# A change to a kernel

A Trainium2 kernel in Tile for eight cores. Each change is traced through the code before it is run; then its result is given, and at the end why.

## The inputs

From the reference program:

~~~python
D_MODEL = 2048
BATCH = 1
SEQ = 256
DEPTH = 1
N_MIXERS = 3
CHUNK = 128
A_WIDTH = D_MODEL
A_HEADS = 8
A_HEAD_DIM = A_WIDTH // A_HEADS
B_WIDTH = D_MODEL
B_GROUPS = 4
B_GROUP_DIM = B_WIDTH // B_GROUPS
POOL_WINDOWS = (2, 4, 8, 16)
C_WIDTH = D_MODEL
CONV_WIDTH = 31
N_EXPERTS = 16
N_GROUPS = 4
EXPERTS_PER_GROUP = N_EXPERTS // N_GROUPS
TOP_K = 2
D_EXPERT = D_MODEL // 2
EXPERT_BLOCK = 128
RMS_EPS = 1e-6
LN_EPS = 1e-5
kernel_name = 'hybrid_gmlp_pool_conformer_grouped_moe'
_drawn_inputs = setup_float32
def setup_float32(seed: int = 0) -> dict:
    key = jax.random.key(0)
    ks = iter(jax.random.split(key, 32))
    nrm = lambda shape, scale: jax.random.normal(next(ks), shape, jnp.float32) * scale
    na, nb, nc = (len(range(m, DEPTH, N_MIXERS)) for m in range(N_MIXERS))
    out_scale = (2.0 * DEPTH) ** -0.5
    return {
        'x': nrm((BATCH, SEQ, D_MODEL), 1.0),
        'norm_mix_g': 1.0 + nrm((DEPTH, D_MODEL), 0.05),
        'norm_ffn_g': 1.0 + nrm((DEPTH, D_MODEL), 0.05),
        'final_g': 1.0 + nrm((D_MODEL,), 0.05),
        'a_w_in': nrm((na, D_MODEL, 2 * A_WIDTH), D_MODEL ** -0.5),
        'a_v_gain': 1.0 + nrm((na, A_WIDTH), 0.05),
        'a_w_s': nrm((na, A_HEADS, CHUNK, CHUNK), 0.5 * CHUNK ** -0.5),
        'a_b_s': 1.0 + nrm((na, A_HEADS, CHUNK), 0.1),
        'a_w_out': nrm((na, A_WIDTH, D_MODEL), A_WIDTH ** -0.5 * out_scale),
        'b_w_in': nrm((nb, D_MODEL, B_WIDTH), D_MODEL ** -0.5),
        'b_w_grp': nrm((nb, B_GROUPS, B_GROUP_DIM, B_GROUP_DIM), B_GROUP_DIM ** -0.5),
        'b_b_grp': nrm((nb, B_GROUPS, B_GROUP_DIM), 0.02),
        'b_scale': 1.0 + nrm((nb, B_WIDTH), 0.1),
        'b_w_out': nrm((nb, B_WIDTH, D_MODEL), B_WIDTH ** -0.5 * out_scale),
        'c_w_in': nrm((nc, D_MODEL, 2 * C_WIDTH), D_MODEL ** -0.5),
        'c_dw_w': nrm((nc, CONV_WIDTH, C_WIDTH), CONV_WIDTH ** -0.5),
        'c_dw_b': nrm((nc, C_WIDTH), 0.02),
        'c_ln_g': 1.0 + nrm((nc, C_WIDTH), 0.05),
        'c_ln_b': nrm((nc, C_WIDTH), 0.02),
        'c_w_out': nrm((nc, C_WIDTH, D_MODEL), C_WIDTH ** -0.5 * out_scale),
        'router_w': nrm((D_MODEL, N_EXPERTS), D_MODEL ** -0.5),
        'router_b': nrm((N_EXPERTS,), 0.01),
        'moe_w_gate': nrm((DEPTH, N_EXPERTS, D_MODEL, D_EXPERT), D_MODEL ** -0.5),
        'moe_w_up': nrm((DEPTH, N_EXPERTS, D_MODEL, D_EXPERT), D_MODEL ** -0.5),
        'moe_w_down': nrm((DEPTH, N_EXPERTS, D_EXPERT, D_MODEL), D_EXPERT ** -0.5 * out_scale),
    }
def setup_float32(seed=0):
    import zlib
    import numpy as np
    out = dict(_drawn_inputs(seed))
    spreads = {}
    factors = {}
    for name, (base, spread) in spreads.items():
        noise = np.random.default_rng([zlib.crc32(name.encode()), seed]).standard_normal(out[name].shape)
        drawn = base * np.exp(spread * noise) if base else spread * noise
        out[name] = __import__('jax').numpy.asarray(drawn.astype(out[name].dtype))
    for name, factor in factors.items():
        out[name] = (out[name] * factor).astype(out[name].dtype)
    return out
def setup_inputs():
    return {k: jnp.asarray(v).astype(jnp.bfloat16) for k, v in setup_float32(0).items()}
~~~

## The kernel

This version passes the check below. Lines that stand in the diff are not repeated here, as marked.

~~~python
import concourse.bass as bass
import concourse.tile as tile
from concourse import mybir
F32 = mybir.dt.float32
BF = mybir.dt.bfloat16
ALU = mybir.AluOpType
ACTF = mybir.ActivationFunctionType
AX = mybir.AxisListType
ALL = ("core_a", "core_b", "hbm")
# ... lines 10 to 15 stand in the diff
        "a_w_s": (None, ALL, None, None),
        "a_b_s": (None, ALL, None),
        "a_v_gain": (None, ALL),
        "router_w": (ALL, None),
        "moe_w_gate": (None, ALL, None, None),
        "moe_w_up": (None, ALL, None, None),
        "moe_w_down": (None, ALL, None, None),
    }
def kernel(tc, ins, outs):
    nc = tc.nc
# ... lines 26 to 31 stand in the diff
            return sb.tile(shape, dt, name=name)
        def big(shape, name):
# ... lines 34 to 89 stand in the diff
            onesf = tl([128, 128], F32, "onesf")
# ... lines 91 to 167 stand in the diff
            wsS = tl([128, 2, 128], BF, "wsS")
# ... lines 169 to 268 stand in the diff
                pg = pst("mm", [128, 2, 2 * W], F32, 4)
                for q in range(2):
# ... lines 271 to 292 stand in the diff
                    pg = pst("mm", [128, 2, W], F32, 4)
                    pu = pst("mm", [128, 2, W], F32, 4)
                    for q in range(2):
                        for pp, nm in ((pg, "g"), (pu, "u")):
# ... lines 297 to 345 stand in the diff
~~~

## The check

Each version is built for the chip and then run in the instruction-level simulator with its race detector on. The run must end, and the outputs must be finite and agree with the reference within bounds. A version can fail by a data race, a semaphore race, a deadlock, NaN or inf, wrong values, a read of memory that it has not written, or a refusal by the build. The simulator fills memory that was never written with NaN and refuses most reads of bytes that still belong to an earlier tile. Tile gives a tile its slot at its first write; tiles of one tag take their slots in the order in which the code first writes them, while other ready work may be reordered; a deadlock over slots is found when the kernel is built.

## Change 1, to the kernel above

~~~diff
--- before.py
+++ after.py
@@ -10,6 +10,7 @@
 GROUPS = [list(range(8))]
 W = 96
 EPS = 1e-6
+BLOCKS = [(0, 512), (512, 512), (1024, 512), (1536, 256), (1792, 256)]
 def input_shard_spec():
     return {
         "a_w_out": (None, None, ALL),
@@ -26,6 +27,7 @@
     V, A, P, T, S = nc.vector, nc.scalar, nc.gpsimd, nc.tensor, nc.sync
     x = ins["x"][0]
     out = outs[0]
+    NB = len(BLOCKS)
     with tc.sbuf_pool(name="sb", bufs=1) as sb, tc.sbuf_pool(name="wr", bufs=15) as wr, \
             tc.psum_pool(name="ps", bufs=1) as ps:
         def tl(shape, dt, name):
@@ -34,56 +36,42 @@
             return wr.tile(shape, BF, name=name, tag="wpiece")
         def pst(tag, shape, dt=F32, bufs=2):
             return ps.tile(shape, dt, name=tag, tag=tag, bufs=bufs)
-        bufs_out = {}
         ssq_all = tl([128, 8, 2], F32, "ssq_all")
         gall = tl([128, 8, 2, 256], BF, "gall")
         rall = tl([128, 8, 34], F32, "rall")
         hall = tl([128, 2, 8, 256], BF, "hall")
-        a2a = [tl([128, 8, 128], BF, f"a2a{j}") for j in range(4)]
-        fall = tl([128, 8, 2, 4, 64], BF, "fall")
-        fssq = tl([128, 8, 2], F32, "fssq")
+        a2a = [tl([128, 8, 2, w // 8], BF, f"a2a{j}") for j, (_, w) in enumerate(BLOCKS)]
+        fall = [tl([128, 8, 2 * (w // 8)], BF, f"fall{j}") for j, (_, w) in enumerate(BLOCKS[:-1])]
+        fall.append(tl([128, 8, BLOCKS[-1][1] // 8 + 2], F32, "falln"))
         with tc.collective(
             replica_groups=GROUPS,
-            shared_outs=[ssq_all[:], gall[:], rall[:], hall[:], *[t[:] for t in a2a], fall[:], fssq[:]],
-            sems=10,
+            shared_outs=[ssq_all[:], gall[:], rall[:], hall[:], *[t[:] for t in a2a], *[t[:] for t in fall]],
+            sems=4 + 2 * NB,
         ) as cc:
             sems = list(cc.sems)
             def bcast(dst, src, dst_full, **kw):
                 s = sems.pop()
                 n = cc.remote_dma_broadcast_einops(dst, src, remote_sem=s, **kw)
                 cc.wait_inc(s, n, acquire=[dst_full])
+            A.preload_act_table(ACTF.Gelu_apprx_tanh)
+            cst = tl([36, 128], BF, "cst")
+            V.memset(cst[:], 0.0)
             xt = big([128, 2, 2048], "xt")
-            for c in range(2):
-                S.dma_start(out=xt[:, c, :], in_=x[c * 128:(c + 1) * 128, :])
+            S.dma_start(out=xt[:, 0, :], in_=x[0:128, :])
+            A.dma_start(out=cst[0:16, :], in_=ins["norm_mix_g"][0].rearrange("(k p) -> k p", p=128))
+            S.dma_start(out=xt[:, 1, :], in_=x[128:256, :])
             pid = S.partition_id()
             wv = big([128, 16, 256], "wv")
             wu = big([128, 16, 256], "wu")
             wo = big([128, 16, 256], "wo")
             w_in = ins["a_w_in"][0]
-            S.dma_start(out=wv[:], in_=w_in[:, bass.ds(pid * 256 + 2048, 256)].rearrange("(k p) f -> p k f", p=128))
+            for h in range(2):
+                S.dma_start(out=wv[:, h * 8:h * 8 + 8, :], in_=w_in[h * 1024:(h + 1) * 1024, bass.ds(pid * 256 + 2048, 256)].rearrange("(k p) f -> p k f", p=128))
             S.dma_start(out=wu[:], in_=w_in[:, bass.ds(pid * 256, 256)].rearrange("(k p) f -> p k f", p=128))
             S.dma_start(out=wo[:], in_=ins["a_w_out"][0].rearrange("(k p) f -> p k f", p=128))
             xs = tl([128, 2, 256], BF, "xs")
             S.dma_start(out=xs[:], in_=x[:, bass.ds(pid * 256, 256)].rearrange("(c p) f -> p c f", p=128))
-            gmix = tl([128, 16], BF, "gmix")
-            gffn = tl([128, 16], BF, "gffn")
-            gffn_c = tl([128, 2], BF, "gffn_c")
-            ws = tl([128, 128], BF, "ws")
-            bsb = tl([128, 128], BF, "bsb")
-            gain = tl([128, 2], BF, "gain")
-            rw = tl([128, 2, 16], BF, "rw")
-            rb = tl([128, 16], BF, "rb")
-            gfin = tl([128, 4, 64], BF, "gfin")
-            with nc.allow_non_contiguous_dma(reason="small vectors"):
-                A.dma_start(out=gmix[:], in_=ins["norm_mix_g"][0].rearrange("(k p) -> p k", p=128))
-                A.dma_start(out=ws[:], in_=ins["a_w_s"][0, 0])
-                A.dma_start(out=bsb[:], in_=ins["a_b_s"][0].partition_broadcast(128) if False else ins["a_b_s"][0, 0:1, :].to_broadcast([128, 128]))
-                A.dma_start(out=gain[:], in_=ins["a_v_gain"][0].rearrange("(k p) -> p k", p=128))
-                A.dma_start(out=rw[:], in_=ins["router_w"][:, :].rearrange("(k p) f -> p k f", p=128))
-                A.dma_start(out=rb[:], in_=ins["router_b"][:].unsqueeze(0).to_broadcast([128, 16]))
-                A.dma_start(out=gffn[:], in_=ins["norm_ffn_g"][0].rearrange("(k p) -> p k", p=128))
-                S.dma_start(out=gffn_c[:], in_=ins["norm_ffn_g"][0, bass.ds(pid * 256, 256)].rearrange("(k p) -> p k", p=128))
-                S.dma_start(out=gfin[:], in_=ins["final_g"][:].rearrange("(j s f) -> s j f", j=4, s=8)[bass.ds(pid, 1)].to_broadcast([128, 4, 64]))
+            S.dma_start(out=cst[34:36, :], in_=ins["norm_ffn_g"][0, bass.ds(pid * 256, 256)].rearrange("(k p) -> k p", p=128))
             ident = tl([128, 128], BF, "ident")
             identf = tl([128, 128], F32, "identf")
             ones = tl([128, 128], BF, "ones")
@@ -91,77 +79,126 @@
             ustrict = tl([128, 128], BF, "ustrict")
             tmask = tl([128, 128], F32, "tmask")
             iota = tl([128, 128], F32, "iota")
-            lm4 = tl([128, 4, 4], F32, "lm4")
+            iotar = tl([128, 128], F32, "iotar")
+            ntl4 = tl([128, 4, 4], F32, "ntl4")
             nhalf = tl([128, 2], F32, "nhalf")
-            V.memset(nhalf[:], -0.5)
             V.memset(onesf[:], 1.0)
             V.memset(ones[:], 1.0)
+            V.memset(nhalf[:], -0.5)
+            vpid = V.partition_id()
             P.affine_select(out=identf[:], in_=onesf[:], pattern=[[1, 128]], compare_op=ALU.is_equal, fill=0.0, base=0, channel_multiplier=-1)
             V.tensor_copy(ident[:], identf[:])
+            bsb = tl([128, 128], BF, "bsb")
+            ws = tl([128, 128], BF, "ws")
+            gainb = tl([128, 256], BF, "gainb")
+            rw = tl([128, 2, 16], BF, "rw")
+            rb = tl([128, 16], BF, "rb")
+            gfin = tl([128, 256], BF, "gfin")
+            P.dma_start(out=cst[16:32, :], in_=ins["norm_ffn_g"][0].rearrange("(k p) -> k p", p=128))
+            P.dma_start(out=ws[:], in_=ins["a_w_s"][0, 0])
+            P.dma_start(out=gainb[:], in_=ins["a_v_gain"][0:1, :].to_broadcast([128, 256]))
+            bs1 = tl([1, 128], BF, "bs1")
+            P.dma_start(out=bs1[:], in_=ins["a_b_s"][0, 0:1, :])
+            P.dma_start(out=rw[:], in_=ins["router_w"][:, :].rearrange("(k p) f -> p k f", p=128))
+            P.dma_start(out=rb[:], in_=ins["router_b"][:].unsqueeze(0).to_broadcast([128, 16]))
             P.affine_select(out=tmask[:], in_=onesf[:], pattern=[[1, 128]], compare_op=ALU.is_ge, fill=0.0, base=0, channel_multiplier=-1)
             P.affine_select(out=ustrict[:], in_=ones[:], pattern=[[1, 128]], compare_op=ALU.is_gt, fill=0.0, base=0, channel_multiplier=-1)
-            P.affine_select(out=lm4[:], in_=onesf[:, 0:16].rearrange("p (e j) -> p e j", e=4), pattern=[[1, 4], [-1, 4]], compare_op=ALU.is_gt, fill=0.0, base=0, channel_multiplier=0)
             P.iota(iota[:], pattern=[[1, 128]], base=0, channel_multiplier=0, allow_small_or_imprecise_dtypes=True)
-            rwg = tl([128, 2, 16], F32, "rwg")
-            V.tensor_tensor(out=rwg[:], in0=rw[:], in1=gffn_c[:].unsqueeze(2).to_broadcast([128, 2, 16]), op=ALU.mult)
-            wsT = tl([128, 128], F32, "wsT")
-            tp = pst("tp", [128, 128], BF)
-            T.transpose(tp[:], ws[:], ident[:])
-            V.tensor_tensor(out=wsT[:], in0=tp[:], in1=tmask[:], op=ALU.mult)
-            gate, up, down = ins["moe_w_gate"][0], ins["moe_w_up"][0], ins["moe_w_down"][0]
-            yT = big([128, 16, 256], "yT")
-            y = big([128, 2, 2048], "y")
-            pieces = []
-            tiles = {}
+            P.iota(iotar[:], pattern=[[-1, 128]], base=127, channel_multiplier=0, allow_small_or_imprecise_dtypes=True)
+            V.memset(ntl4[:], 0.0)
+            for e in range(1, 4):
+                V.memset(ntl4[:, e, 0:e], -1e-30)
+            hid = [tl([128, 8, 128], BF, f"hid{e}") for e in range(2)]
             for e in range(2):
-                for b in range(4):
-                    for nm, src in (("g", gate), ("u", up)):
-                        pieces.append(((nm, e, b), src[e, :, b * 256:(b + 1) * 256].rearrange("(k p) f -> p k f", p=128), [128, 16, 256]))
-            for j in range(4):
-                for e in range(2):
-                    pieces.append((("d", e, j), down[e, :, j * 512:(j + 1) * 512].rearrange("(m p) f -> p m f", p=128), [128, 8, 512]))
+                P.memset(hid[e][:], 0.0)
+            gall_t = tl([128, 36], F32, "gvecs")
+            tpg = pst("tp", [128, 16], BF)
+            T.transpose(tpg[:], cst[0:16, :], ident[0:16, 0:16])
+            V.tensor_copy(gall_t[:, 0:16], tpg[:])
+            gmix = gall_t[:, 0:16]
+            gffn = gall_t[:, 16:32]
             def rstd_of(ssum, name, n):
                 var = tl([128, n], F32, name + "_v")
                 r = tl([128, n], F32, name)
                 V.tensor_scalar(out=var[:], in0=ssum, scalar1=1.0 / 2048, scalar2=EPS, op0=ALU.mult, op1=ALU.add)
                 P.tensor_tensor(out=r[:], in0=var[:], in1=nhalf[:, 0:n], op=ALU.pow)
                 return r
+            yT = big([128, 16, 256], "yT")
             ssx = tl([128, 2], F32, "ssx")
             sc0 = tl([128, 2048], BF, "sc0")
-            for c in range(2):
-                A.activation(out=sc0[:], in_=xt[:, c, :], func=ACTF.Square, accum_out=ssx[:, c:c + 1])
-                r = rstd_of(ssx[:, c:c + 1], f"rx{c}", 1)
-                V.tensor_scalar(out=y[:, c, :], in0=xt[:, c, :], scalar1=r[:], scalar2=None, op0=ALU.mult)
+            sc3 = tl([128, 2048], BF, "sc3")
+            for c in range(2):
                 for k4 in range(4):
                     tp = pst("tp", [128, 4, 128], BF)
                     for q in range(4):
                         k = k4 * 4 + q
-                        T.transpose(tp[:, q, :], y[:, c, k * 128:(k + 1) * 128], ident[:])
-                    V.tensor_tensor(out=yT[:, k4 * 4:k4 * 4 + 4, c * 128:(c + 1) * 128], in0=tp[:],
-                                    in1=gmix[:, k4 * 4:k4 * 4 + 4].unsqueeze(2).to_broadcast([128, 4, 128]), op=ALU.mult)
+                        T.transpose(tp[:, q, :], xt[:, c, k * 128:(k + 1) * 128], ident[:])
+                    if k4 % 2 == 0:
+                        V.tensor_tensor(out=yT[:, k4 * 4:k4 * 4 + 4, c * 128:(c + 1) * 128], in0=tp[:],
+                                        in1=gmix[:, k4 * 4:k4 * 4 + 4].unsqueeze(2).to_broadcast([128, 4, 128]), op=ALU.mult)
+                    else:
+                        for q in range(4):
+                            k = k4 * 4 + q
+                            A.activation(out=yT[:, k, c * 128:(c + 1) * 128], in_=tp[:, q, :], func=ACTF.Copy, scale=gmix[:, k:k + 1])
+            A.activation(out=sc0[:], in_=xt[:, 0, :], func=ACTF.Square, accum_out=ssx[:, 0:1])
+            V.scalar_tensor_tensor(out=sc3[:], in0=xt[:, 1, :], scalar=1.0, in1=xt[:, 1, :], op0=ALU.mult, op1=ALU.mult, accum_out=ssx[:, 1:2])
+            rx = rstd_of(ssx[:], "rx", 2)
+            gate, up, down = ins["moe_w_gate"][0], ins["moe_w_up"][0], ins["moe_w_down"][0]
+            tiles = {}
             prev = []
-            for key, src, shp in pieces:
-                t = wr.tile(shp, BF, name="wpiece", tag="wpiece")
-                d = S.dma_start(out=t[:], in_=src)
-                if len(prev) >= 2:
-                    tc.add_manual_dep(d.ins, prev[-2].ins.name, mybir.DependencyInfo(mybir.DependencyClass.Sync, mybir.DependencyReason.DATA), reason="pace")
+            def load(dst, src):
+                d = S.dma_start(out=dst, in_=src)
+                if len(prev) >= 3:
+                    tc.add_manual_dep(d.ins, prev[-3].ins.name, mybir.DependencyInfo(mybir.DependencyClass.Sync, mybir.DependencyReason.DATA), reason="pace")
                 prev.append(d)
-                tiles[key] = t
+            for e in range(2):
+                for b in range(4):
+                    for nm, src in (("g", gate), ("u", up)):
+                        t = big([128, 16, 256], "wpiece")
+                        for h in range(2):
+                            load(t[:, h * 8:h * 8 + 8, :], src[e, h * 1024:(h + 1) * 1024, b * 256:(b + 1) * 256].rearrange("(k p) f -> p k f", p=128))
+                        tiles[(nm, e, b)] = t
+            for j, (c0, w) in enumerate(BLOCKS):
+                for e in range(2):
+                    t = big([128, 8, w], "wpiece")
+                    n = w // 256
+                    for h in range(n):
+                        load(t[:, h * 8 // n:(h + 1) * 8 // n, :], down[e, h * 1024 // n:(h + 1) * 1024 // n, c0:c0 + w].rearrange("(m p) f -> p m f", p=128))
+                    tiles[("d", e, j)] = t
             vg = tl([128, 2, 256], BF, "vg")
+            vgg = tl([128, 2, 256], BF, "vgg")
             ssv = tl([128, 2], F32, "ssv")
             for c in range(2):
                 pv = pst("mm", [128, 512], F32, 4)
                 for k in range(16):
                     T.matmul(pv[:, 0:256], yT[:, k, c * 128:(c + 1) * 128], wv[:, k, :], start=(k == 0), stop=(k == 15))
-                A.activation(out=vg[:, c, :], in_=pv[:, 0:256], func=ACTF.Gelu_apprx_tanh)
-                A.activation(out=sc0[:, 0:256], in_=vg[:, c, :], func=ACTF.Square, accum_out=ssv[:, c:c + 1])
+                A.activation(out=vg[:, c, :], in_=pv[:, 0:256], func=ACTF.Gelu_apprx_tanh, scale=rx[:, c:c + 1])
+                V.scalar_tensor_tensor(out=sc3[:, 0:256], in0=vg[:, c, :], scalar=1.0, in1=vg[:, c, :], op0=ALU.mult, op1=ALU.mult, accum_out=ssv[:, c:c + 1])
             bcast(ssq_all[:], ssv[:], ssq_all[:], repeat="R p f -> S p R f")
+            V.tensor_tensor(out=vgg[:], in0=vg[:], in1=gainb[:].unsqueeze(1).to_broadcast([128, 2, 256]), op=ALU.mult)
+            ub = tl([128, 2, 256], BF, "ub")
             uT = tl([128, 2, 256], BF, "uT")
-            for dt in range(2):
+            for c in range(2):
                 pu = pst("mm", [128, 512], F32, 4)
                 for k in range(16):
-                    T.matmul(pu[:, 0:256], wu[:, k, dt * 128:(dt + 1) * 128], yT[:, k, :], start=(k == 0), stop=(k == 15))
-                A.activation(out=uT[:, dt, :], in_=pu[:, 0:256], func=ACTF.Gelu_apprx_tanh)
+                    T.matmul(pu[:, 0:256], yT[:, k, c * 128:(c + 1) * 128], wu[:, k, :], start=(k == 0), stop=(k == 15))
+                A.activation(out=ub[:, c, :], in_=pu[:, 0:256], func=ACTF.Gelu_apprx_tanh, scale=rx[:, c:c + 1])
+                tp = pst("tp", [128, 2, 128], BF)
+                for dt in range(2):
+                    T.transpose(tp[:, dt, :], ub[:, c, dt * 128:(dt + 1) * 128], ident[:])
+                V.tensor_copy(uT[:, :, c * 128:(c + 1) * 128], tp[:])
+            wsT = tl([128, 128], BF, "wsT")
+            tp = pst("tp", [128, 128], BF)
+            T.transpose(tp[:], ws[:], ident[:])
+            V.tensor_tensor(out=wsT[:], in0=tp[:], in1=tmask[:], op=ALU.mult)
+            tpg = pst("tp", [128, 36], BF)
+            T.transpose(tpg[:], cst[0:36, :], ident[0:36, 0:36])
+            V.tensor_copy(gall_t[:, 16:36], tpg[:, 16:36])
+            rwg = tl([128, 2, 16], F32, "rwg")
+            V.tensor_tensor(out=rwg[:], in0=rw[:], in1=gall_t[:, 34:36].unsqueeze(2).to_broadcast([128, 2, 16]), op=ALU.mult)
+            fg = ins["final_g"]
+            for j, (c0, w) in enumerate(BLOCKS):
+                P.dma_start(out=gfin[:, c0 // 8:(c0 + w) // 8], in_=fg[:].unsqueeze(0)[:, bass.ds(P.partition_id() * (w // 8) + c0, w // 8)].to_broadcast([128, w // 8]))
             sv2 = tl([128, 2], F32, "sv2")
             V.tensor_reduce(out=sv2[:], in_=ssq_all[:].rearrange("p r f -> p f r"), axis=AX.X, op=ALU.add)
             rv = rstd_of(sv2[:], "rv", 2)
@@ -169,100 +206,80 @@
             for c in range(2):
                 V.tensor_scalar(out=wsS[:, c, :], in0=wsT[:], scalar1=rv[:, c:c + 1], scalar2=None, op0=ALU.mult)
             gT = tl([128, 2, 256], BF, "gT")
-            psv = pst("mm", [128, 2, 2, 128], F32, 4)
             for dt in range(2):
+                psv = pst("mm", [128, 2, 128], F32, 4)
                 for c in range(2):
-                    T.matmul(psv[:, dt, c, :], vg[:, c, dt * 128:(dt + 1) * 128], wsS[:, c, :], start=True, stop=True)
-            svt = tl([128, 2, 2, 128], F32, "svt")
-            for dt in range(2):
-                V.scalar_tensor_tensor(out=svt[:, dt], in0=psv[:, dt], scalar=gain[:, dt:dt + 1], in1=bsb[:].unsqueeze(1).to_broadcast([128, 2, 128]), op0=ALU.mult, op1=ALU.add)
-                V.tensor_tensor(out=gT[:, dt, :], in0=svt[:, dt].rearrange("p c t -> p (c t)"), in1=uT[:, dt, :], op=ALU.mult)
+                    T.matmul(psv[:, c, :], ones[0:1, :], bs1[:], start=True, stop=False)
+                    T.matmul(psv[:, c, :], vgg[:, c, dt * 128:(dt + 1) * 128], wsS[:, c, :], start=False, stop=True)
+                V.tensor_tensor(out=gT[:, dt, :], in0=psv[:].rearrange("p c t -> p (c t)"), in1=uT[:, dt, :], op=ALU.mult)
             bcast(gall[:], gT[:], gall[:], repeat="R p d f -> S p R d f")
             hf = tl([128, 2, 256], F32, "hf")
             hb = tl([128, 2, 256], BF, "hb")
             pk = tl([128, 2, 17], F32, "pk")
+            hT = tl([128, 2, 256], F32, "hT")
             for c in range(2):
                 pm = pst("mm", [128, 512], F32, 4)
                 for k in range(16):
                     T.matmul(pm[:, 0:256], gall[:, k // 2, k % 2, c * 128:(c + 1) * 128], wo[:, k, :], start=(k == 0), stop=(k == 15))
                 V.tensor_tensor(out=hf[:, c, :], in0=pm[:, 0:256], in1=xs[:, c, :], op=ALU.add)
+                A.activation(out=sc0[:, 0:256], in_=hf[:, c, :], func=ACTF.Square, accum_out=pk[:, c, 16:17])
                 A.activation(out=hb[:, c, :], in_=hf[:, c, :], func=ACTF.Copy)
-                A.activation(out=sc0[:, 0:256], in_=hf[:, c, :], func=ACTF.Square, accum_out=pk[:, c, 16:17])
-            hT = tl([128, 2, 256], F32, "hT")
+            plg = pst("mm", [128, 2, 16], F32, 4)
             for c in range(2):
                 tpf = pst("mm", [128, 2, 128], F32, 4)
                 for dt in range(2):
                     T.transpose(tpf[:, dt, :], hf[:, c, dt * 128:(dt + 1) * 128], identf[:])
                 V.tensor_copy(hT[:, :, c * 128:(c + 1) * 128], tpf[:])
-            plg = pst("mm", [128, 2, 16], F32, 4)
-            for c in range(2):
                 for dt in range(2):
                     T.matmul(plg[:, c, :], hT[:, dt, c * 128:(c + 1) * 128], rwg[:, dt, :], start=(dt == 0), stop=(dt == 1))
             V.tensor_copy(pk[:, :, 0:16], plg[:])
             bcast(rall[:], pk[:].rearrange("p c f -> p (c f)"), rall[:], repeat="R p f -> S p R f")
             bcast(hall[:], hb[:], hall[:], repeat="R p c f -> S p c R f")
+            A.preload_act_table(ACTF.Exp)
             rs = tl([128, 2, 17], F32, "rs")
             V.tensor_reduce(out=rs[:].rearrange("p c f -> p (c f)"), in_=rall[:].rearrange("p r f -> p f r"), axis=AX.X, op=ALU.add)
             rh = rstd_of(rs[:, :, 16], "rh", 2)
             lg = tl([128, 2, 16], F32, "lg")
-            V.tensor_tensor(out=lg[:], in0=rs[:, :, 0:16], in1=rh[:].unsqueeze(2).to_broadcast([128, 2, 16]), op=ALU.mult)
             mx = tl([128, 2], F32, "mx")
-            V.tensor_reduce(out=mx[:], in_=lg[:], axis=AX.X, op=ALU.max)
-            V.tensor_tensor(out=lg[:], in0=lg[:], in1=mx[:].unsqueeze(2).to_broadcast([128, 2, 16]), op=ALU.subtract)
+            V.tensor_reduce(out=mx[:], in_=rs[:, :, 0:16], axis=AX.X, op=ALU.max)
+            V.tensor_tensor(out=lg[:], in0=rs[:, :, 0:16], in1=mx[:].unsqueeze(2).to_broadcast([128, 2, 16]), op=ALU.subtract)
             ex = tl([128, 2, 16], F32, "ex")
-            A.activation(out=ex[:], in_=lg[:], func=ACTF.Exp)
             se = tl([128, 2], F32, "se")
-            V.tensor_reduce(out=se[:], in_=ex[:], axis=AX.X, op=ALU.add)
-            V.reciprocal(se[:], se[:])
-            pr = tl([128, 2, 16], F32, "pr")
-            V.tensor_tensor(out=pr[:], in0=ex[:], in1=se[:].unsqueeze(2).to_broadcast([128, 2, 16]), op=ALU.mult)
             sel = tl([128, 2, 16], F32, "sel")
-            V.tensor_tensor(out=sel[:], in0=pr[:], in1=rb[:].unsqueeze(1).to_broadcast([128, 2, 16]), op=ALU.add)
+            for c in range(2):
+                A.activation(out=ex[:, c, :], in_=lg[:, c, :], func=ACTF.Exp, scale=rh[:, c:c + 1], accum_out=se[:, c:c + 1])
+                V.scalar_tensor_tensor(out=sel[:, c, :], in0=rb[:], scalar=se[:, c:c + 1], in1=ex[:, c, :], op0=ALU.mult, op1=ALU.add)
+            A.preload_act_table(ACTF.Silu)
             def ranks(v, n, name):
                 gt = tl([128, n, 4, 4], F32, name + "gt")
-                ge = tl([128, n, 4, 4], F32, name + "ge")
                 rk = tl([128, n, 4], F32, name + "rk")
-                vj = v.unsqueeze(2).to_broadcast([128, n, 4, 4])
-                ve = v.unsqueeze(3).to_broadcast([128, n, 4, 4])
-                V.tensor_tensor(out=gt[:], in0=vj, in1=ve, op=ALU.is_gt)
-                V.tensor_tensor(out=ge[:], in0=vj, in1=ve, op=ALU.is_ge)
-                V.tensor_tensor(out=ge[:], in0=ge[:], in1=lm4[:].unsqueeze(1).to_broadcast([128, n, 4, 4]), op=ALU.mult)
-                V.tensor_tensor(out=gt[:], in0=gt[:], in1=ge[:], op=ALU.max)
+                V.tensor_tensor(out=gt[:], in0=v.unsqueeze(2).to_broadcast([128, n, 4, 4]), in1=v.unsqueeze(3).to_broadcast([128, n, 4, 4]), op=ALU.subtract)
+                V.tensor_tensor(out=gt[:], in0=gt[:], in1=ntl4[:].unsqueeze(1).to_broadcast([128, n, 4, 4]), op=ALU.is_gt)
                 V.tensor_reduce(out=rk[:], in_=gt[:], axis=AX.X, op=ALU.add)
                 return rk
             sel4 = sel[:].rearrange("p c (g e) -> p (c g) e", e=4)
             rk = ranks(sel4, 8, "re")
-            m4 = tl([128, 8, 4], F32, "m4")
-            V.tensor_scalar(out=m4[:], in0=rk[:], scalar1=1.5, scalar2=None, op0=ALU.is_lt)
             sm = tl([128, 8, 4], F32, "sm")
-            V.tensor_tensor(out=sm[:], in0=sel4, in1=m4[:], op=ALU.mult)
+            V.scalar_tensor_tensor(out=sm[:], in0=rk[:], scalar=1.5, in1=sel4, op0=ALU.is_lt, op1=ALU.mult)
             gs = tl([128, 2, 4], F32, "gs")
             V.tensor_reduce(out=gs[:].rearrange("p c g -> p (c g)"), in_=sm[:], axis=AX.X, op=ALU.add)
             rg = ranks(gs[:], 2, "rg")
             V.tensor_scalar(out=rg[:], in0=rg[:], scalar1=0.5, scalar2=None, op0=ALU.is_lt)
-            V.tensor_tensor(out=m4[:], in0=m4[:], in1=rg[:].rearrange("p c g -> p (c g)").unsqueeze(2).to_broadcast([128, 8, 4]), op=ALU.mult)
+            m4 = tl([128, 8, 4], BF, "m4")
+            V.scalar_tensor_tensor(out=m4[:], in0=rk[:], scalar=1.5, in1=rg[:].rearrange("p c g -> p (c g)").unsqueeze(2).to_broadcast([128, 8, 4]), op0=ALU.is_lt, op1=ALU.mult)
             m16 = m4[:].rearrange("p (c g) e -> p c (g e)", c=2)
-            V.tensor_tensor(out=pr[:], in0=pr[:], in1=m16, op=ALU.mult)
-            V.tensor_reduce(out=se[:], in_=pr[:], axis=AX.X, op=ALU.add)
-            V.reciprocal(se[:], se[:])
-            V.tensor_tensor(out=pr[:], in0=pr[:], in1=se[:].unsqueeze(2).to_broadcast([128, 2, 16]), op=ALU.mult)
-            vpid = V.partition_id()
-            mo = tl([128, 2, 2], BF, "mo")
-            gw = tl([128, 2, 2], F32, "gw")
-            V.tensor_copy(mo[:], m16[:, :, bass.ds(vpid * 2, 2)])
-            V.tensor_copy(gw[:], pr[:, :, bass.ds(vpid * 2, 2)])
-            prk = pst("mm", [128, 2, 2], F32, 4)
-            T.matmul(prk[:, 0, :], ustrict[:], mo[:, 0, :], start=True, stop=True)
-            T.matmul(prk[:, 1, :], ones[:], mo[:, 0, :], start=True, stop=False)
-            T.matmul(prk[:, 1, :], ustrict[:], mo[:, 1, :], start=False, stop=True)
+            prk = pst("mm", [128, 2, 16], F32, 4)
+            T.matmul(prk[:, 0, :], ustrict[:], m16[:, 0, :], start=True, stop=True)
+            T.matmul(prk[:, 1, :], ones[:], m16[:, 0, :], start=True, stop=False)
+            T.matmul(prk[:, 1, :], ustrict[:], m16[:, 1, :], start=False, stop=True)
             slot = tl([128, 2, 2], F32, "slot")
-            V.tensor_scalar(out=slot[:], in0=mo[:], scalar1=-1000.0, scalar2=1000.0, op0=ALU.mult, op1=ALU.add)
-            V.tensor_tensor(out=slot[:], in0=slot[:], in1=prk[:], op=ALU.add)
-            V.tensor_scalar(out=slot[:, :, 1], in0=slot[:, :, 1], scalar1=-1.0, scalar2=127.0, op0=ALU.mult, op1=ALU.add)
+            V.tensor_scalar(out=slot[:], in0=m16[:, :, bass.ds(vpid * 2, 2)], scalar1=-1000.0, scalar2=1000.0, op0=ALU.mult, op1=ALU.add)
+            V.tensor_tensor(out=slot[:], in0=slot[:], in1=prk[:, :, bass.ds(vpid * 2, 2)], op=ALU.add)
             sab = tl([128, 2, 2, W], BF, "sab")
             for c in range(2):
-                V.tensor_scalar(out=sab[:, c, 0, :], in0=iota[:, 0:W], scalar1=slot[:, c, 0:1], scalar2=rh[:, c:c + 1], op0=ALU.is_equal, op1=ALU.mult)
-                V.tensor_scalar(out=sab[:, c, 1, :], in0=iota[:, 128 - W:128], scalar1=slot[:, c, 1:2], scalar2=rh[:, c:c + 1], op0=ALU.is_equal, op1=ALU.mult)
+                for e in range(2):
+                    src = iota[:, 0:W] if e == 0 else iotar[:, 128 - W:128]
+                    V.tensor_scalar(out=sab[:, c, e, :], in0=src, scalar1=slot[:, c, e:e + 1], scalar2=rh[:, c:c + 1], op0=ALU.is_equal, op1=ALU.mult)
             xT = tl([128, 16, 2, W], BF, "xT")
             hv = hall[:].rearrange("p c r f -> p c (r f)")
             for k2 in range(8):
@@ -271,22 +288,28 @@
                     k = k2 * 2 + q
                     for c in range(2):
                         T.matmul(pg[:, q, :], hv[:, c, k * 128:(k + 1) * 128], sab[:, c].rearrange("p e w -> p (e w)"), start=(c == 0), stop=(c == 1))
-                V.tensor_tensor(out=xT[:, k2 * 2:k2 * 2 + 2].rearrange("p k e w -> p k (e w)"), in0=pg[:],
-                                in1=gffn[:, k2 * 2:k2 * 2 + 2].unsqueeze(2).to_broadcast([128, 2, 2 * W]), op=ALU.mult)
+                if k2 % 2 == 0:
+                    V.tensor_tensor(out=xT[:, k2 * 2:k2 * 2 + 2].rearrange("p k e w -> p k (e w)"), in0=pg[:],
+                                    in1=gffn[:, k2 * 2:k2 * 2 + 2].unsqueeze(2).to_broadcast([128, 2, 2 * W]), op=ALU.mult)
+                else:
+                    for q in range(2):
+                        k = k2 * 2 + q
+                        A.activation(out=xT[:, k].rearrange("p e w -> p (e w)"), in_=pg[:, q, :], func=ACTF.Copy, scale=gffn[:, k:k + 1])
+            ge = tl([128, 2, 16], F32, "ge")
+            gw = tl([128, 2, 2], F32, "gw")
+            sg = tl([128, 2], F32, "sgs")
+            V.tensor_tensor(out=ge[:], in0=ex[:], in1=m16, op=ALU.mult)
+            V.tensor_reduce(out=sg[:], in_=ge[:], axis=AX.X, op=ALU.add)
+            V.reciprocal(sg[:], sg[:])
+            V.tensor_tensor(out=gw[:], in0=ge[:, :, bass.ds(vpid * 2, 2)], in1=sg[:].unsqueeze(2).to_broadcast([128, 2, 2]), op=ALU.mult)
             sc1 = tl([128, 128], F32, "sc1")
             sc2 = tl([128, 128], F32, "sc2")
             scm = tl([128, 2, 128], BF, "scm")
             cm = tl([128, 2, 128], BF, "cm")
             for c in range(2):
                 V.tensor_scalar(out=sc1[:], in0=iota[:], scalar1=slot[:, c, 0:1], scalar2=gw[:, c, 0:1], op0=ALU.is_equal, op1=ALU.mult)
-                V.tensor_scalar(out=sc2[:], in0=iota[:], scalar1=slot[:, c, 1:2], scalar2=gw[:, c, 1:2], op0=ALU.is_equal, op1=ALU.mult)
+                V.tensor_scalar(out=sc2[:], in0=iotar[:], scalar1=slot[:, c, 1:2], scalar2=gw[:, c, 1:2], op0=ALU.is_equal, op1=ALU.mult)
                 V.tensor_tensor(out=scm[:, c, :], in0=sc1[:], in1=sc2[:], op=ALU.add)
-                tp = pst("tp", [128, 128], BF)
-                T.transpose(tp[:], scm[:, c, :], ident[:])
-                V.tensor_copy(cm[:, c, :], tp[:])
-            hid = [tl([128, 8, 128], BF, f"hid{e}") for e in range(2)]
-            for e in range(2):
-                P.memset(hid[e][:], 0.0)
             for e in range(2):
                 lo = 0 if e == 0 else 128 - W
                 for b in range(4):
@@ -297,49 +320,70 @@
                             wt = tiles[(nm, e, b)]
                             for k in range(16):
                                 T.matmul(pp[:, q, :], wt[:, k, q * 128:(q + 1) * 128], xT[:, k, e, :], start=(k == 0), stop=(k == 15))
-                    sg = sb.tile([128, 2, W], F32, name="sg", tag="sg", bufs=2)
-                    A.activation(out=sg[:], in_=pg[:], func=ACTF.Silu)
-                    V.tensor_tensor(out=hid[e][:, b * 2:b * 2 + 2, lo:lo + W], in0=sg[:], in1=pu[:], op=ALU.mult)
-            fin = tl([128, 2, 4, 64], BF, "fin")
-            hfin = tl([128, 4, 2, 64], F32, "hfin")
-            ssf = tl([128, 2, 4], F32, "ssf")
-            for j in range(4):
+                    sgt = sb.tile([128, 2, W], F32, name="sg", tag="sg", bufs=2)
+                    A.activation(out=sgt[:], in_=pg[:], func=ACTF.Silu)
+                    V.tensor_tensor(out=hid[e][:, b * 2:b * 2 + 2, lo:lo + W], in0=sgt[:], in1=pu[:], op=ALU.mult)
+                if e == 0:
+                    for c in range(2):
+                        tp = pst("tp", [128, 128], BF)
+                        T.transpose(tp[:], scm[:, c, :], ident[:])
+                        V.tensor_copy(cm[:, c, :], tp[:])
+            hfin = tl([128, 2, 256], F32, "hfin")
+            ssf = tl([128, 2, NB], F32, "ssf")
+            fin = [tl([128, 2 * (w // 8)], BF, f"fin{j}") for j, (_, w) in enumerate(BLOCKS[:-1])]
+            fin.append(tl([128, BLOCKS[-1][1] // 8 + 2], F32, "finn"))
+            def down_block(j):
+                c0, w = BLOCKS[j]
                 py = pst("mm", [128, 512], F32, 4)
                 n = 0
                 for e in range(2):
                     for m in range(8):
-                        T.matmul(py[:], hid[e][:, m, :], tiles[("d", e, j)][:, m, :], start=(n == 0), stop=(n == 15))
+                        T.matmul(py[:, 0:w], hid[e][:, m, :], tiles[("d", e, j)][:, m, :], start=(n == 0), stop=(n == 15))
                         n += 1
                 yb = sb.tile([128, 512], BF, name="yb", tag="yb", bufs=2)
-                A.activation(out=yb[:], in_=py[:], func=ACTF.Copy)
-                ob = sb.tile([128, 8, 2, 64], BF, name="ob", tag="ob", bufs=4)
+                A.activation(out=yb[:, 0:w], in_=py[:, 0:w], func=ACTF.Copy)
+                ob = sb.tile([128, 8, 2, 64], BF, name="ob", tag="ob", bufs=3)
+                obv = ob[:].rearrange("p s c f -> p (s c f)")[:, 0:2 * w].rearrange("p (s c f) -> p s c f", s=8, c=2)
                 for c in range(2):
-                    po = pst("mm", [128, 512], F32, 4)
-                    T.matmul(po[:], cm[:, c, :], yb[:], start=True, stop=True)
+                    po = pst("po", [128, 512], F32, 2)
+                    T.matmul(po[:, 0:w], cm[:, c, :], yb[:, 0:w], start=True, stop=True)
                     if c == 0:
-                        V.tensor_copy(ob[:, :, c, :], po[:].rearrange("p (s f) -> p s f", s=8))
+                        V.tensor_copy(obv[:, :, c, :], po[:, 0:w].rearrange("p (s f) -> p s f", s=8))
                     else:
-                        A.activation(out=ob[:, :, c, :], in_=po[:].rearrange("p (s f) -> p s f", s=8), func=ACTF.Copy)
-                bcast(a2a[j][:], ob[:].rearrange("p s c f -> p s (c f)"), a2a[j][:], rearrange="R p S f -> S p R f")
-                pr2 = pst("mm", [128, 2, 64], F32, 4)
+                        A.activation(out=obv[:, :, c, :], in_=po[:, 0:w].rearrange("p (s f) -> p s f", s=8), func=ACTF.Copy)
+                bcast(a2a[j][:].rearrange("p r c f -> p r (c f)"), obv.rearrange("p s c f -> p s (c f)"), a2a[j][:], rearrange="R p S f -> S p R f")
+            def sum_block(j):
+                c0, w = BLOCKS[j]
+                f = w // 8
+                pr2 = pst("tp", [128, 2, f], F32)
                 for r in range(8):
-                    T.matmul(pr2[:].rearrange("p c f -> p (c f)"), ident[:], a2a[j][:, r, :], start=(r == 0), stop=(r == 7))
-                V.tensor_tensor(out=hfin[:, j], in0=pr2[:], in1=hv[:, :, bass.ds(vpid * 64 + j * 512, 64)], op=ALU.add)
+                    T.matmul(pr2[:].rearrange("p c f -> p (c f)"), ident[:], a2a[j][:, r].rearrange("p c f -> p (c f)"), start=(r == 0), stop=(r == 7))
+                hfj = hfin[:, :, c0 // 8:c0 // 8 + f]
+                V.tensor_tensor(out=hfj, in0=pr2[:], in1=hv[:, :, bass.ds(vpid * f + c0, f)], op=ALU.add)
                 for c in range(2):
-                    V.scalar_tensor_tensor(out=sc1[:, 0:64], in0=hfin[:, j, c, :], scalar=1.0, in1=hfin[:, j, c, :], op0=ALU.mult, op1=ALU.mult, accum_out=ssf[:, c, j:j + 1])
-                V.tensor_tensor(out=fin[:, :, j, :], in0=hfin[:, j], in1=gfin[:, j, :].unsqueeze(1).to_broadcast([128, 2, 64]), op=ALU.mult)
-            ssl = tl([128, 2], F32, "ssl")
-            V.tensor_reduce(out=ssl[:], in_=ssf[:], axis=AX.X, op=ALU.add)
-            bcast(fssq[:], ssl[:], fssq[:], repeat="R p f -> S p R f")
-            bcast(fall[:].rearrange("p r c j f -> p r (c j f)"), fin[:].rearrange("p c j f -> p (c j f)"), fall[:], repeat="R p f -> S p R f")
+                    V.scalar_tensor_tensor(out=sc1[:, 0:f], in0=hfj[:, c, :], scalar=1.0, in1=hfj[:, c, :], op0=ALU.mult, op1=ALU.mult, accum_out=ssf[:, c, j:j + 1])
+                V.tensor_tensor(out=(fin[j][:, 0:f].bitcast(BF) if j == NB - 1 else fin[j][:]).rearrange("p (c f) -> p c f", c=2), in0=hfj, in1=gfin[:, c0 // 8:c0 // 8 + f].unsqueeze(1).to_broadcast([128, 2, f]), op=ALU.mult)
+                if j == NB - 1:
+                    V.tensor_reduce(out=fin[j][:, f:f + 2], in_=ssf[:], axis=AX.X, op=ALU.add)
+                bcast(fall[j][:], fin[j][:], fall[j][:], repeat="R p f -> S p R f")
+            for j in range(NB):
+                down_block(j)
+                if j >= 1:
+                    sum_block(j - 1)
+            sum_block(NB - 1)
             sf2 = tl([128, 2], F32, "sf2")
-            V.tensor_reduce(out=sf2[:], in_=fssq[:].rearrange("p r f -> p f r"), axis=AX.X, op=ALU.add)
+            fl = fall[NB - 1]
+            fN = BLOCKS[NB - 1][1] // 8
+            V.tensor_reduce(out=sf2[:], in_=fl[:, :, fN:fN + 2].rearrange("p r f -> p f r"), axis=AX.X, op=ALU.add)
             rf = rstd_of(sf2[:], "rf", 2)
-            o = big([128, 2, 4, 8, 64], "o")
-            for c in range(2):
-                for j in range(4):
-                    if j < 2:
-                        V.tensor_scalar(out=o[:, c, j], in0=fall[:, :, c, j, :], scalar1=rf[:, c:c + 1], scalar2=None, op0=ALU.mult)
+            o = [big([128, 2048], f"o{c}") for c in range(2)]
+            for c in range(2):
+                for j, (c0, w) in enumerate(BLOCKS):
+                    f = w // 8
+                    dst = o[c][:, c0:c0 + w].rearrange("p (r f) -> p r f", r=8)
+                    src = (fall[j][:, :, 0:f].bitcast(BF) if j == NB - 1 else fall[j][:])[:, :, c * f:(c + 1) * f]
+                    if j in (0, 2):
+                        A.activation(out=dst, in_=src, func=ACTF.Copy, scale=rf[:, c:c + 1])
                     else:
-                        A.activation(out=o[:, c, j], in_=fall[:, :, c, j, :], func=ACTF.Copy, scale=rf[:, c:c + 1])
-                S.dma_start(out=out[0, c * 128:(c + 1) * 128, :], in_=o[:, c].rearrange("p j r f -> p (j r f)"))
+                        V.tensor_scalar(out=dst, in0=src, scalar1=rf[:, c:c + 1], scalar2=None, op0=ALU.mult)
+                S.dma_start(out=out[0, c * 128:(c + 1) * 128, :], in_=o[c][:])
~~~

### Trace

1. Hunks in order.
   - BLOCKS: five column blocks, widths 512, 512, 512, 256, 256.
   - Setup: `a2a` and `fall` become five tiles each, the last `fall` being F32 [128,8,34]; `sems=4 + 2 * NB`; gain vectors arrive as rows of `cst`; `wv` is loaded in halves.
   - Constants: `iotar` and `ntl4` are new, `lm4` goes, `hid` memsets move up, `gall_t` comes from transposes.
   - Front: x is transposed unnormalised and `rx` becomes the Gelu scale; weights load in halves paced by `prev[-3]`; `u` is built token-major, then transposed.
   - Mixing: `bs1` enters by a one-row matmul and the gain through `vgg`.
   - Router: softmax unnormalised, ranks by difference, `prk` 16 wide.
   - Experts: xT evacuation split over two engines; `cm` transposes inside the loop.
   - Tail: new tag `po`, `ob` bufs 3, sum lagging down by one block, two `o` tiles.

2. Semaphores. Broadcasts pop ssq_all, gall, rall and hall (4), a2a five times, fall five times: 14. The list holds 4 + 10 = 14, so each wait has its own semaphore and no pop fails.

3. PSUM banks. `tp` 2, `mm` 4, `po` 2: eight banks of eight. The largest tile in `mm` is 512 F32, one bank; `pr2` in `tp` is at most 512 bytes. Exactly full, legal.

4. SBUF space. `wr` takes 15 × 8192 = 122880 bytes.
   - For `sb`: collective tiles 64+8192+1088+8192+8192+8256 = 33984; cst and xs 1280; constants 3424; small weights 1888 counting the unused `bsb`; hid 4096; gall_t through rx 8448.
   - vg through wsS 5120; gT through hT 6304; router 672+1024; slot, sab, xT 6944; ge through cm 2240; sg 1536; hfin, ssf 2112; fin 1056; yb, ob 8192; the end 96.
   - The sum is 88416. The Trainium skill's SBUF page leaves about 208 KiB, about 212,800, after descriptor scratch; less 122880 that is about 89,900. It fits by about 1,500 bytes.

5. Ring of 15 `wpiece` slots. First writes: xt, wv, wu, wo, yT (0–4), gate/up pieces 5–20, down pieces 21–30, o 31–32. Tile 15 waits for xt, whose readers are transposes and squares, none behind a piece. Tile 18 waits for yT, tile 19 for wo, tile 20 for (g,0,0), tile 30 for tile 15 = (g,1,1). Tile 31 needs tile 16 = (u,1,1). Every awaited reader depends only on lower pieces. Sync issues them in order, and the pace edge points backwards. Can the queue stall something needed? After the pieces only the `out` stores stand on Sync among the printed instructions. No cycle.

6. Are `cst` bytes all written? The memset covers [36,128]; DMAs fill 0:16, 16:32 and 34:36; rows 32–33 stay zero. `cst[0:16, :]` and `cst[0:36, :]` transpose into 16 and 36 BF columns, even counts, the output dtype equal to the input's. gall_t[:,0:16] precedes every use of gmix; 16:36 precedes rwg and gffn.

7. Deferred norm. pv has tokens on partitions, so `scale=rx[:, c:c + 1]` is per token. The `u` matmul swapped operands, so its scale is per token too; the transpose restores `uT[:, dt, t]`. The squares fill separate columns of ssx before `rx`.

8. psv: `ones[0:1, :]` × bs1 starts the group and vgg × wsS adds. For c=1 the start clears the bank's bits, as the PSUM page says, but c=0 has finished and its data stays. Result: sum(v·gain·w) + b[t], equal to the old affine. `bsb` is never read.

9. `plg` is first written after tpf of c=0; its c=0 group closes before c=1 starts. Four `mm` slots serve pm0, pm1, tpf0, plg; tpf1 takes pm0's slot, freed by the hf add.

10. Router. exp(rh·(rs − mx)) with rh > 0 equals the old exponent. sel = ex + rb·se is the old sel times se, positive per token, so order and group sums keep order. For ranks, ntl4[e,j] = −1e-30 for j<e, else 0: a zero difference counts only for j<e, which is the old tie rule. gw = masked ex over its sum, the old weight. m4 holds 0/1, exact in BF.

11. `prk[:, :, bass.ds(vpid * 2, 2)]` reads PSUM at a register offset: 4-byte elements, highest start 14 of 16, the other input in SBUF, so a single PSUM input. Slot for e=1 is no longer flipped; iotar[j] = 127 − j matches when j = 127 − slot, and columns 32..127 agree with `lo`.

12. Weight halves. For w=512, h=1: tile rows 4:8, DRAM rows 512:1024. For w=256: one load over 0:8. Gate: 8:16 from 1024:2048. Each tile is fully written.

13. Tail indices. Block 3: c0=1536, f=32; obv covers 512 elements as (8,2,32); a2a[3] is [128,8,2,32]; hv starts at vpid·32+1536; gfin columns 192:224 come from final_g at pid·32+1536. hfin uses 192:224. Consistent. Block 0 gives 0:64, block 4 gives 224:256.

14. Last block packing. fin[4] has 34 F32; 0:32 bitcast gives 64 BF = (2,32); columns 32:34 receive the ssf sums over five filled columns. Could paired BF read as F32 be NaN? The exponent comes from the upper BF, which is finite. The receiver slices 0:32 of each row of 34 and bitcasts to [128,8,64]; `fl[:, :, fN:fN + 2]` gives the sums by c.

15. `ob` reuse is new: block 3 takes block 0's slot while block 0's broadcast might still be reading. Arrival of a2a[0] here proves other cores' sends, not the end of this core's. The send is traced with `ob` as source, and a Tile release depends on all accessors, so the block 3 copy waits on that read. The internals of the send are not printed; this is the weakest closing.

16. Cross-core order: d0, d1, s0, d2, s1, d3, s2, d4, s3, s4. TensorE blocks in s(j) on sends that every core makes before its own s(j). No circular wait. `po` has two banks, and each of its tiles is read by one engine, VectorE for c=0 and ScalarE for c=1.

17. cm transposes stand after e=0's pieces, read scm written earlier, and precede down_block. hid memsets on GpSimd precede the products into the same tiles, ordered by tile dependency.

18. Weighing: no fault followed to an end. The riskiest new access is the rewrite of an `ob` slot after an outgoing broadcast, closed by the tile release on the traced source in `bcast(a2a[j][:]...`; next is the space margin of about 1,500 bytes. The forecast is that the version passes.

Verdict before the run: it passes the check (chance of passing: 82 in 100).

### Result

The version passed the check.

## Why change 1 passed

A near version produced NaN or inf:

~~~text
concourse.bass_interp.WorkerFailure: Worker process crashed during simulation: 1 (exit code 1), 2 (exit code 1), 3 (exit code 1), 4 (exit code 1), 5 (exit code 1), 6 (exit code 1), 7 (exit code 1), 8 (exit code 1)
Worker 1 raised bass_rust.NonfiniteError: tp_422 has 256 nan elements, 10%
(The other workers' errors are in this exception's `raised`, and on stderr.)
~~~

From that version to this one (the hunks that bear on the fault; 5 others are left out):

~~~diff
--- before.py
+++ after.py
@@ -55,4 +56,5 @@
             A.preload_act_table(ACTF.Gelu_apprx_tanh)
             cst = tl([36, 128], BF, "cst")
+            V.memset(cst[:], 0.0)
             xt = big([128, 2, 2048], "xt")
             S.dma_start(out=xt[:, 0, :], in_=x[0:128, :])
~~~

The place where the near version breaks is `cst`. Loads fill rows 0:16, 16:32 and 34:36, so no load reaches rows 32 and 33. Yet `T.transpose(tpg[:], cst[0:36, :], ident[0:36, 0:36])` reads all 36 rows, and `V.tensor_copy(gall_t[:, 16:36], tpg[:, 16:36])` copies 20 columns, with 32 and 33 among them. `V.memset(cst[:], 0.0)` writes the whole tile before the loads, and Tile orders these overlapping writes.

The near version lacks that memset. Its message gives "tp_422 has 256 nan elements, 10%". Two unwritten rows become two columns over 128 partitions, which is 256 elements. The copy reads 128 × 20 = 2560 elements, and 256 of 2560 is 10%, so the counts fit this copy. The message names the tile but not the reader; among the printed reads of `tp` tiles only this copy takes 2560 elements, so the counts single it out.

The deciding rule comes from the check's statement that never-written memory holds NaN. Later code reads `gall_t` only at 0:16, 16:32 and 34:36, so the two columns feed no result; the checker objects to the values on the way. The effect of leftover bytes on a chip was not run.

The trace in hindsight. The forecast was right. Step 6 decided it: "the memset covers [36,128]" and "rows 32–33 stay zero" give the fact that the near run tests. The recounts agree: 14 semaphores, eight PSUM banks, 88416 bytes in `sb` with small tiles padded to 32 bytes, and tile 30 waiting for tile 15.

Step 18 ranked the `ob` slot as riskiest, while the near run broke at `cst`. Step 15 rested on unprinted internals of the send; the pass settles that doubt for the simulator only. The space margin of step 4 is settled for this build.

To carry over. When several small vectors are packed into one tile at chosen rows and the whole tile is transposed, count the rows that the loads write against the rows that are read, and find the line that writes each gap.
